# Second-layer input transposes: the last column pair of the updated residual moves from the tensor engine to 32×32 vector-engine transposes into the same PSUM bank

A Trainium2 kernel in raw Bass, reviewed for correctness before it was run.

## The reference

~~~python
import jax, jax.numpy as jnp
from jax import lax
import numpy as np
D_MODEL = 2048
BATCH = 1
SEQ = 256
DEPTH = 2
N_MIXERS = 2
N_HEADS = 16
HEAD_DIM = D_MODEL // N_HEADS
ATTN_WIDTH = N_HEADS * HEAD_DIM
MOBA_BLOCK = 256
MOBA_TOPK = 3
Q_CHUNK = 8
ROPE_THETA = 10000.0
CONV_WIDTH = D_MODEL
CONV_K = 31
RMS_EPS = 1e-6
LN_EPS = 1e-5
NEG = -1e30
N_ATTN_LAYERS = (DEPTH + 1) // 2
N_CONV_LAYERS = DEPTH // 2
kernel_name = "hybrid_moba_conformer_sandwich"
def rms_norm(x, g):
    xf = x.astype(jnp.float32)
    y = xf * lax.rsqrt(jnp.mean(xf * xf, axis=-1, keepdims=True) + RMS_EPS)
    return (y * g.astype(jnp.float32)).astype(x.dtype)
def layer_norm(x, g, b):
    xf = x.astype(jnp.float32)
    mu = jnp.mean(xf, axis=-1, keepdims=True)
    var = jnp.mean(jnp.square(xf - mu), axis=-1, keepdims=True)
    y = (xf - mu) * lax.rsqrt(var + LN_EPS)
    return (y * g.astype(jnp.float32) + b.astype(jnp.float32)).astype(x.dtype)
def apply_rope(t):
    s, d = t.shape[2], t.shape[3]
    half = d // 2
    inv_freq = 1.0 / (ROPE_THETA ** (jnp.arange(half, dtype=jnp.float32) * 2.0 / d))
    ang = jnp.arange(s, dtype=jnp.float32)[:, None] * inv_freq[None, :]
    cos, sin = jnp.cos(ang), jnp.sin(ang)
    tf = t.astype(jnp.float32)
    t1, t2 = tf[..., :half], tf[..., half:]
    return jnp.concatenate([t1 * cos - t2 * sin, t2 * cos + t1 * sin], axis=-1).astype(t.dtype)
def moba_attention(q, k, v):
    b, h, s, d = q.shape
    nb = -(-s // MOBA_BLOCK)
    pad = nb * MOBA_BLOCK - s
    kp = jnp.pad(k, ((0, 0), (0, 0), (0, pad), (0, 0)))
    vp = jnp.pad(v, ((0, 0), (0, 0), (0, pad), (0, 0)))
    k_blk = kp.reshape(b, h, nb, MOBA_BLOCK, d)
    v_blk = vp.reshape(b, h, nb, MOBA_BLOCK, d)
    k_mean = jnp.mean(k_blk.astype(jnp.float32), axis=3)
    scale = d ** -0.5
    q_blk = jnp.arange(s) // MOBA_BLOCK
    gate = jnp.einsum('bhsd,bhnd->bhsn', q.astype(jnp.float32), k_mean)
    past = jnp.arange(nb)[None, :] < q_blk[:, None]
    gate = jnp.where(past, gate, NEG)
    kk = min(MOBA_TOPK, nb)
    _, sel = lax.top_k(gate, kk)
    sel_valid = sel < q_blk[:, None]
    b_idx = jnp.arange(b)[:, None, None, None]
    h_idx = jnp.arange(h)[None, :, None, None]
    n_chunks = s // Q_CHUNK
    def chunk(c):
        start = c * Q_CHUNK
        qc = lax.dynamic_slice_in_dim(q, start, Q_CHUNK, axis=2)
        selc = lax.dynamic_slice_in_dim(sel, start, Q_CHUNK, axis=2)
        validc = lax.dynamic_slice_in_dim(sel_valid, start, Q_CHUNK, axis=2)
        j = start // MOBA_BLOCK
        k_own = lax.dynamic_index_in_dim(k_blk, j, axis=2, keepdims=False)
        v_own = lax.dynamic_index_in_dim(v_blk, j, axis=2, keepdims=False)
        k_sel = k_blk[b_idx, h_idx, selc]
        v_sel = v_blk[b_idx, h_idx, selc]
        s_own = jnp.einsum('bhqd,bhkd->bhqk', qc, k_own).astype(jnp.float32) * scale
        s_sel = jnp.einsum('bhqd,bhqnkd->bhqnk', qc, k_sel).astype(jnp.float32) * scale
        qpos = start + jnp.arange(Q_CHUNK)
        kpos = j * MOBA_BLOCK + jnp.arange(MOBA_BLOCK)
        s_own = jnp.where(kpos[None, :] <= qpos[:, None], s_own, NEG)
        s_sel = jnp.where(validc[..., None], s_sel, NEG)
        scores = jnp.concatenate(
            [s_own, s_sel.reshape(b, h, Q_CHUNK, kk * MOBA_BLOCK)], axis=-1)
        p = jax.nn.softmax(scores, axis=-1).astype(v.dtype)
        p_own = p[..., :MOBA_BLOCK]
        p_sel = p[..., MOBA_BLOCK:].reshape(b, h, Q_CHUNK, kk, MOBA_BLOCK)
        return (jnp.einsum('bhqk,bhkd->bhqd', p_own, v_own)
                + jnp.einsum('bhqnk,bhqnkd->bhqd', p_sel, v_sel))
    outs = lax.map(chunk, jnp.arange(n_chunks))
    return outs.transpose(1, 2, 0, 3, 4).reshape(b, h, s, d)
def moba_mixer(hn, w_in, w_out):
    b, s, _ = hn.shape
    proj = hn @ w_in
    q, k, v, z = jnp.split(proj, 4, axis=-1)
    to_heads = lambda t: t.reshape(b, s, N_HEADS, HEAD_DIM).transpose(0, 2, 1, 3)
    q, k, v = apply_rope(to_heads(q)), apply_rope(to_heads(k)), to_heads(v)
    o = moba_attention(q, k, v).transpose(0, 2, 1, 3).reshape(b, s, ATTN_WIDTH)
    return (o * jax.nn.silu(z)) @ w_out
def conformer_mixer(hn, w_in, b_in, w_dw, b_dw, ln_g, ln_b, w_out, b_out):
    proj = hn @ w_in
    ab = proj[..., :2 * CONV_WIDTH] + b_in
    z = proj[..., 2 * CONV_WIDTH:]
    a, g = jnp.split(ab, 2, axis=-1)
    u = a * jax.nn.sigmoid(g)
    u = lax.conv_general_dilated(
        u, w_dw[:, None, :].astype(u.dtype), window_strides=(1,),
        padding=((CONV_K - 1, 0),), dimension_numbers=('NWC', 'WIO', 'NWC'),
        feature_group_count=CONV_WIDTH) + b_dw
    u = jax.nn.silu(layer_norm(u, ln_g, ln_b))
    return (u * jax.nn.silu(z)) @ w_out + b_out
def setup_inputs(seed: int = 0) -> dict:
    key = jax.random.key(seed)
    ks = jax.random.split(key, 16)
    f32 = jnp.float32
    nrm = lambda k, shape, scale: jax.random.normal(k, shape, f32) * scale
    return {
        "x": nrm(ks[0], (BATCH, SEQ, D_MODEL), 1.0),
        "pre_norm_g": 1.0 + nrm(ks[1], (DEPTH, D_MODEL), 0.05),
        "post_norm_g": 1.0 + nrm(ks[2], (DEPTH, D_MODEL), 0.05),
        "attn_w_in": nrm(ks[3], (N_ATTN_LAYERS, D_MODEL, 4 * ATTN_WIDTH), D_MODEL ** -0.5),
        "attn_w_out": nrm(ks[4], (N_ATTN_LAYERS, ATTN_WIDTH, D_MODEL), ATTN_WIDTH ** -0.5),
        "conv_w_in": nrm(ks[5], (N_CONV_LAYERS, D_MODEL, 3 * CONV_WIDTH), D_MODEL ** -0.5),
        "conv_b_in": nrm(ks[6], (N_CONV_LAYERS, 2 * CONV_WIDTH), 0.02),
        "conv_w_dw": nrm(ks[7], (N_CONV_LAYERS, CONV_K, CONV_WIDTH), CONV_K ** -0.5),
        "conv_b_dw": nrm(ks[8], (N_CONV_LAYERS, CONV_WIDTH), 0.02),
        "conv_ln_g": 1.0 + nrm(ks[9], (N_CONV_LAYERS, CONV_WIDTH), 0.05),
        "conv_ln_b": nrm(ks[10], (N_CONV_LAYERS, CONV_WIDTH), 0.02),
        "conv_w_out": nrm(ks[11], (N_CONV_LAYERS, CONV_WIDTH, D_MODEL), CONV_WIDTH ** -0.5),
        "conv_b_out": nrm(ks[12], (N_CONV_LAYERS, D_MODEL), 0.02),
    }
def reference(x, pre_norm_g, post_norm_g, attn_w_in, attn_w_out, conv_w_in, conv_b_in,
              conv_w_dw, conv_b_dw, conv_ln_g, conv_ln_b, conv_w_out, conv_b_out):
    for i in range(DEPTH):
        hn = rms_norm(x, pre_norm_g[i])
        li = i // N_MIXERS
        if i % N_MIXERS == 0:
            y = moba_mixer(hn, attn_w_in[li], attn_w_out[li])
        else:
            y = conformer_mixer(hn, conv_w_in[li], conv_b_in[li], conv_w_dw[li], conv_b_dw[li],
                                conv_ln_g[li], conv_ln_b[li], conv_w_out[li], conv_b_out[li])
        x = x + rms_norm(y, post_norm_g[i])
    return x
_drawn_inputs = setup_inputs
def setup_inputs(seed=0):
    import zlib
    import numpy as np
    out = dict(_drawn_inputs(seed))
    spreads = {}
    factors = {'conv_b_in': 4.332, 'conv_ln_b': 4.847}
    for name, (base, spread) in spreads.items():
        noise = np.random.default_rng([zlib.crc32(name.encode()), seed]).standard_normal(out[name].shape)
        drawn = base * np.exp(spread * noise) if base else spread * noise
        out[name] = __import__('jax').numpy.asarray(drawn.astype(out[name].dtype))
    for name, factor in factors.items():
        out[name] = (out[name] * factor).astype(out[name].dtype)
    return out
~~~

## The kernel before

This version passed the check below.

Parts that the change does not touch are left out, as marked.

~~~python
import numpy as np
from contextlib import ExitStack
import concourse.bass as bass
from concourse import mybir
P = 128
SEQ = 256
D = 2048
MT = SEQ // P
KT = D // P
NCOL = 512
SL_K = 2
SLICES = KT // SL_K
RING = 4
LOADS = 4
G = 4
NG = D // NCOL
HALF = 64
TAPS = 31
PAD = TAPS - 1
UW = PAD + SEQ
SCALE = float(P) ** -0.5
RMS_EPS = 1e-6
LN_EPS = 1e-5
S_QKVZ = 0
S_OUT0 = S_QKVZ + 4 * NG * SLICES
S_AG = S_OUT0 + NG * SLICES
S_Z = S_AG + 2 * NG * SLICES
S_OUT1 = S_Z + NG * SLICES
V_PRE0, V_PRE1, V_BA, V_BG, V_BDW, V_LNG, V_LNB = range(0, 7 * KT, KT)
NPRE = 2 * KT
NVEC = 5 * KT
X_CHUNKS = ((0, 1), (1, 2), (2, 4), (4, 8), (8, 12), (12, KT))
ROW_SQUARES_AT = {9: (0, 1), 11: (2, 3)}
FIRST_MEAN_AT = 11
EVICT_Q = 11
FIRST_EVICT_Q, FIRST_TURN_Q = 12, 17
ROOT_AT = 27
STAT_AT = 25
ROWS_AT = (7, 9, 11, 23)
LEAD = 2
SPLIT_AFTER = ((), (), (), (3,), (4, 5), (6,), (7, 8), (9,))
FINE = 3
STAGED = 7
OUT_PARTS = ([slice(c, c + NCOL) for c in range(0, D, NCOL)],
             [slice(512, 1024), slice(1024, 1536), slice(1536, 1856), slice(1856, D)])
POOL_PARTS = [slice(0, 256), slice(256, 512)]
BLK = 32
BIASED_AT = {(0, 20): 1, (1, 14): 2, (2, 9): 3, (3, 5): 4, (4, 2): 5, (4, 26): 6, (5, 22): 7}
GLU_AT = {(0, 25): 1, (1, 19): 2, (2, 14): 3, (3, 10): 4, (4, 7): 5, (5, 1): 6, (5, 27): 7}
OUT1_ORDER = tuple([(n, k + i) for k in (0, 2, 4, 6) for n in (0, 1) for i in (0, 1)]
                   + [(n, i) for n in (2, 3) for i in range(SLICES)])
OUT1_LAST = (13, 15, 23, 31)
OUT1_POOL = 10
FINAL_AT = (0, 4, 8, 10)
SILU_AT = (1, 6)
OUT0_ORDER = tuple([(n, i) for n in (0, 1, 2) for i in range(6)] + [(n, i) for n in (0, 1, 2) for i in (6, 7)]
                   + [(3, i) for i in range(SLICES)])
OUT0_LAST = (19, 21, 23, 31)
OUT0_EVICT = (23, 25, 27)
TURN_Q, TURN_K = 15, 24
SCORES_AT = 26
TURN_P, VALUES_AT, GATE_ROWS_AT, TURN_U, SPLIT_U = 2, 4, 7, 8, 13
def build(nc, x, x_cols, vectors, tap_cols, post_g, w_in0, w_out0, w_in1, b_in, w_out1, b_out,
          rope_cos, rope_sin, identity, causal, out):
    f32, f32r = mybir.dt.float32, mybir.dt.float32r
    ALU, ACT, AX = mybir.AluOpType, mybir.ActivationFunctionType, mybir.AxisListType
    ctx = ExitStack()
    with ctx:
        def sem(name):
            return ctx.enter_context(nc.semaphore(name))
        arena = ctx.enter_context(nc.sbuf_tensor("arena", [P, 207 * 256], f32))
        KB = 1024
        base = nc.sbuf_base - 207 * KB
        def at(name, offset, shape, dt=f32):
            size = 4
            for n in shape[1:]:
                size *= n
            if dt == mybir.dt.bfloat16:
                size //= 2
            assert offset + size <= 207 * KB, name
            return nc.alloc_sbuf_tensor_at(name, shape, dt, offset=base + offset)
        raw = at("raw", 0, [P, LOADS, 4, NCOL])
        w_hi = at("w_hi", 32 * KB, [P, RING, SL_K, NCOL], f32r)
        w_lo = at("w_lo", 48 * KB, [P, RING, SL_K, NCOL], f32r)
        xrow = at("xrow", 64 * KB, [P, MT, D])
        A = 80 * KB
        xT_hi = at("xT_hi", A, [P, KT, SEQ], f32r)
        xT_lo = at("xT_lo", A + 16 * KB, [P, KT, SEQ], f32r)
        gpost0 = at("gpost0", A, [P, D])
        B = 112 * KB
        uT_hi = at("uT_hi", B, [P, KT, SEQ], f32r)
        uT_lo = at("uT_lo", B + 16 * KB, [P, KT, SEQ], f32r)
        x_col = at("x_col", B, [P, KT, SEQ])
        c_row = at("c_row", B, [P, MT, D])
        brow = at("brow", B + 16 * KB, [P, 2 * D])
        z_row1 = at("z_row1", B + 16 * KB, [P, MT, D])
        y1 = at("y1", B, [P, MT, D])
        zT = at("zT", B, [P, KT - G, SEQ])
        gpost1 = at("gpost1", A + 16 * KB, [P, D])
        bout = at("bout", A + 24 * KB, [P, D])
# ... lines 101 to 116 left out
        C = 176 * KB
# ... lines 118 to 148 left out
        acc = ctx.enter_context(nc.psum_tensor("acc", [P, 2, MT, NCOL], f32))
        X = [ctx.enter_context(nc.psum_tensor(f"X{i}", [P, NCOL], f32)) for i in range(4)]
# ... lines 151 to 155 left out
        first_lo = [sem(f"first_lo{i}") for i in range(RING)]
        first_used = [sem(f"first_used{i}") for i in range(RING)]
        rows_out = sem("rows_out")
        acc_read = sem("acc_read")
        tile_in = [sem(f"tile_in{i}") for i in range(2 * FINE - 2)]
        half_in = [sem(f"half_in{n}") for n in (1, 2, 3)]
        row_in = [sem(f"row_in{n}") for n in range(NG)]
        col_in = [sem(f"col_in{i}") for i in range(len(X_CHUNKS))]
        tile_xhi = [sem(f"tile_xhi{2 * h}") for h in range(FINE)]
        tile_xlo = sem("tile_xlo")
        tile_whi, tile_wlo = sem("tile_whi"), sem("tile_wlo")
        ident_in = sem("ident_in")
        vec_in = sem("vec_in")
        taps_in = sem("taps_in")
        rope_in = sem("rope_in")
        gpost0_in = sem("gpost0_in")
        bcast1_in = sem("bcast1_in")
        const_set = sem("const_set")
        xT_done = sem("xT_done")
        xhi_ready = sem("xhi_ready")
        xlo_ready = sem("xlo_ready")
        ssq_ready = sem("ssq_ready")
        ms_ready = sem("ms_ready")
        rms_ready = sem("rms_ready")
        rope_step = sem("rope_step")
        qT_ready, kT_ready = sem("qT_ready"), sem("kT_ready")
        s_done = sem("s_done")
        max_ready = sem("max_ready")
        negmax_ready = sem("negmax_ready")
        p_ready = sem("p_ready")
        pT_ready = sem("pT_ready")
        inv_ready = sem("inv_ready")
        pv_done = sem("pv_done")
        u_ready = sem("u_ready")
        uT_ready = sem("uT_ready")
        uhi_ready, ulo_ready = sem("uhi_ready"), sem("ulo_ready")
        sum_ready = sem("sum_ready")
        x1_ready = [sem("x1_ready0"), sem("x1_ready1")]
        agT_done = sem("agT_done")
        sig_ready = sem("sig_ready")
        pad_set = sem("pad_set")
        glu_ready = sem("glu_ready")
        bias_in = sem("bias_in")
        upad_ready = sem("upad_ready")
        tap_ready = sem("tap_ready")
        conv_step = sem("conv_step")
        conv_done = sem("conv_done")
        masked = sem("masked")
        cR_done = sem("cR_done")
        c_ready = sem("c_ready")
        bn_ready = sem("bn_ready")
        mv_ready = sem("mv_ready")
        var_ready = sem("var_ready")
        rstd_ready = sem("rstd_ready")
        stat_ready = sem("stat_ready")
        centred = sem("centred")
        norm_ready = sem("norm_ready")
        zT_done = sem("zT_done")
        z_turned = sem("z_turned")
        silu_ready = sem("silu_ready")
        t_ready = sem("t_ready")
        vhi_ready, vlo_ready = sem("vhi_ready"), sem("vlo_ready")
        y_ready = sem("y_ready")
        yg_ready = sem("yg_ready")
        o_ready = sem("o_ready")
        row0_done = sem("row0_done")
        part_ready = sem("part_ready")
        row1_done = sem("row1_done")
        biased_ready = sem("biased_ready")
        x1_copied = sem("x1_copied")
        scaled = sem("scaled")
        pool_out = sem("pool_out")
        pool_stored = sem("pool_stored")
        stored = sem("stored")
        ov = out.rearrange("b (m p) n -> p (b m) n", p=P)
        def conv_bank(e):
            return X[1 + e % 2]
        def out0_bank(n, m):
            return X[2 + m][:] if n == 2 else acc[:, n % 2, m]
# ... lines 235 to 249 left out
        def col_chunk(t):
            return next(i for i, (_, end) in enumerate(X_CHUNKS) if t < end)
        def units_T(h, m):
            return units(h, m) - SLICES
        def of_tile(t, even, pair, count):
# ... lines 255 to 263 left out
        def _(sp):
# ... lines 265 to 282 left out
            def row_load(n):
                c = slice(n * NCOL, (n + 1) * NCOL)
                sp.dma_start(xrow[:, :, c], xv[:, :, c]).then_inc(row_in[n], 16)
            col_load(0)
            w_load(0, 0, 0, tile_in[0])
# ... lines 288 to 359 left out
            def store(m, c, ready, count):
                sp.wait_ge(ready, count)
                sp.dma_start(ov[:, m, c], xrow[:, m, c]).then_inc(stored, 16)
            for i, c in enumerate(OUT_PARTS[0]):
                store(0, c, o_ready, i + 1)
# ... lines 365 to 370 left out
        def _(pe):
# ... lines 372 to 381 left out
            def slice_products(first, it, per, s, hi, lo, place=None, banks=None, pause=None):
# ... lines 383 to 395 left out
                last.then_inc(w_used[slot], 1)
            def pair_T(rows, bank, tile):
                for i in range(2):
                    for m in range(MT):
                        last = nc.tensor.transpose(bank[:, i * SEQ + m * P:i * SEQ + (m + 1) * P],
                                                   rows[:, m, (tile + i) * P:(tile + i + 1) * P], ident[:])
                return last
            def row_T(h, m):
                pe.wait_ge(x1_ready[m], h + 1)
                for i in range(2):
                    last = nc.tensor.transpose(X[h % 4][:, i * SEQ + m * P:i * SEQ + (m + 1) * P],
                                               xrow[:, m, (2 * h + i) * P:(2 * h + i + 1) * P], ident[:])
                last.then_inc(xT_done, 1)
            def acc_free(b):
                o = b - 2
# ... lines 411 to 416 left out
            def input_T(h):
                for m in range(MT):
                    pe.wait_ge(x1_ready[m], h + 1)
                pe.wait_ge(xlo_ready, units(h - 4, 1))
                pair_T(xrow, X[h % 4], 2 * h).then_inc(xT_done, 1)
            def staged_products(h):
                slot = h % RING
# ... lines 424 to 510 left out
                    values(NG - 1)
            last_slices = range(4 * SLICES - RING, 4 * SLICES)
            for s in last_slices:
                pe.wait_ge(lo_ready[s % RING], rounds(S_OUT0, 0, 0, s))
                last = row_products(S_OUT0, s, 0, uT_hi, uT_lo)
            last.then_inc(row0_done, 1)
            for s in last_slices:
                if s == last_slices[-1]:
                    pe.wait_ge(ulo_ready, NG)
                    pe.wait_ge(ident_in, 16)
                    row_T(0, 0)
                    row_T(1, 0)
                row_products(S_OUT0, s, 1, uT_hi, uT_lo).then_inc(w_used[s % RING], 1)
            acc_free(20)
            def first_rows(h, m):
                pe.wait_ge(first_lo[h], 1)
                pe.wait_ge(xlo_ready, units(h, m))
                last = row_products(S_AG, h, m, xT_hi, xT_lo)
                if m:
                    last.then_inc(first_used[h], 1)
            first_rows(0, 0)
            row_T(2, 0)
            first_rows(1, 0)
            row_T(3, 0)
            first_rows(2, 0)
            row_T(0, 1)
            first_rows(3, 0)
            row_T(1, 1)
            first_rows(0, 1)
            row_T(2, 1)
            first_rows(1, 1)
            row_T(3, 1)
            first_rows(2, 1)
            input_T(4)
            first_rows(3, 1)
            input_T(5)
            for h in range(RING, SLICES):
                pe.wait_ge(xlo_ready, units(h, 1))
                slice_products(S_AG, 0, 16, h, xT_hi, xT_lo)
                if h + 2 < SLICES:
                    input_T(h + 2)
            def conv_input_pair(h, buf, first):
                pe.wait_ge(glu_ready, h + 1)
                if not first:
                    pe.wait_ge(upad_ready, h)
                pair_T(ag_row[:, buf], X[0], 0).then_inc(agT_done, 1)
            def two_blocks(i, first):
                for s in range(SLICES if first else 0, 2 * SLICES):
                    if s % SLICES == 0:
                        if first:
                            acc_free(20 + s // SLICES)
                        else:
                            pe.wait_ge(rows_out, 20 + 2 * i + s // SLICES - 1)
                    slice_products(S_AG, i, 16, s, xT_hi, xT_lo)
                    if s == 3 and not first:
                        conv_input_pair(2 * i - 1, 1, False)
                    if s == (9 if first else 11):
                        conv_input_pair(2 * i, 0, first)
            two_blocks(0, True)
            with pe.Fori(1, NG) as i:
                two_blocks(i, False)
            def conv_rows(j):
                pe.wait_ge(conv_done, G * (j + 1))
                if j:
                    pe.wait_ge(c_ready, MT * j)
                else:
                    pe.wait_ge(upad_ready, 2 * NG)
                for m in range(MT):
                    for c in range(G):
                        last = nc.tensor.transpose(X[3 - 3 * m][:, c * P:(c + 1) * P],
                                                   cT[:, G * j + c, m * P:(m + 1) * P], ident[:])
                    last.then_inc(cR_done, 1)
            def statistics_wide():
                pe.wait_ge(rstd_ready, 1)
                for i, stat in enumerate((mv[:, :, 0], rstd)):
                    for m in range(MT):
                        last = nc.tensor.matmul(X[1][:, i * SEQ + m * P:i * SEQ + (m + 1) * P],
                                                stat[:, m:m + 1].to_broadcast([P, P]), ident[:],
                                                start=True, stop=True)
# ... lines 590 to 629 left out
                return last
            last_products(0).then_inc(row0_done, 1)
            pe.wait_ge(biased_ready, 1)
            last_products(1).then_inc(row1_done, 1)
        @block.scalar
        def _(act):
            def high(first, it, per, s):
                u = first // 2 + s // 2
                slot = s % RING
                if isinstance(it, int) and first + it == 0 and s in (2, 4, 6):
                    act.wait_ge(half_in[s // 2 - 1], 16)
                else:
                    act.wait_ge(raw_ready[u % LOADS], loaded(first, it, per, s))
                half = s % 2
                if apart(first, it, s):
                    nc.scalar.activation(w_first[s][0][:], raw[:, u % LOADS, 2 * half:2 * half + 2], ACT.Copy
                                         ).then_inc(first_hi[s], 1)
                    return
                if first or not isinstance(it, int) or it or s >= RING:
                    act.wait_ge(w_used[slot], rounds(first, it, per, s) - 1)
                nc.scalar.activation(w_hi[:, slot], raw[:, u % LOADS, 2 * half:2 * half + 2], ACT.Copy
                                     ).then_inc(hi_ready[slot], 1)
            def block_rows(first, it, per, s, dst, scale, func=ACT.Copy):
                act.wait_ge(w_used[RING - 1], rounds(first, it, per, s))
                par = ((first + s) // SLICES) % 2
                for m in range(MT):
                    last = nc.scalar.activation(dst[:, m], acc[:, par, m], func, scale=scale[:, m:m + 1])
                last.then_inc(rows_out, 1)
            def row_high(h, m):
                act.wait_ge(xT_done, units_T(h, m))
                if h == RING - 1:
                    act.wait_ge(acc_read, NG)
                for c in range(2):
                    t = 2 * h + c
                    last = nc.scalar.activation(
                        xT_hi[:, t, m * P:(m + 1) * P], X[h % 4][:, c * SEQ + m * P:c * SEQ + (m + 1) * P], ACT.Copy,
                        scale=vec[:, V_PRE1 + t:V_PRE1 + t + 1])
                last.then_inc(xhi_ready, 1)
            def input_high(n):
                act.wait_ge(xT_done, units_T(n, 1))
                for c in range(2):
                    t = 2 * n + c
                    last = nc.scalar.activation(
                        xT_hi[:, t], X[n % 4][:, c * SEQ:(c + 1) * SEQ], ACT.Copy,
                        scale=vec[:, V_PRE1 + t:V_PRE1 + t + 1])
                last.then_inc(xhi_ready, 1)
            def column_high(h):
                act.wait_ge(col_in[col_chunk(2 * h)], 16)
                for t in (2 * h, 2 * h + 1):
                    last = nc.scalar.activation(xT_hi[:, t], x_col[:, t], ACT.Copy,
                                                scale=vec[:, V_PRE0 + t:V_PRE0 + t + 1])
                last.then_inc(xhi_ready, 1)
            def squares(junk, row, m, n, before):
                if before:
                    act.wait_ge(ssq_ready, before)
                nc.scalar.activation(junk, row, ACT.Square, accum_out=ssq[:, m, n:n + 1]).then_inc(ssq_ready, 1)
            act.dma_start(vec[:], vectors).then_inc(vec_in, 16)
            a, b = X_CHUNKS[1]
            act.dma_start(x_col[:, a:b], x_cols[:, a:b]).then_inc(col_in[1], 16)
            act.wait_ge(const_set, 2)
            nc.scalar.activation(small[:, 112:114], m_half, ACT.Copy)
            act.wait_ge(vec_in, 16)
            def tile_high(t):
                h, c = t // 2, t % 2
                if t:
                    act.wait_ge(col_in[col_chunk(t)], 16)
                    nc.scalar.activation(xT_hi[:, t], x_col[:, t], ACT.Copy, scale=vec[:, V_PRE0 + t:V_PRE0 + t + 1]
                                         ).then_inc(xhi_ready if c else tile_xhi[h], 1)
                if t == 3:
                    act.wait_ge(raw_ready[0], 16)
                elif t == 5:
                    act.wait_ge(half_in[0], 16)
                else:
                    act.wait_ge(tile_in[t if t < 3 else 3], 16)
                nc.scalar.activation(w_hi[:, h, c], raw[:, t // 4, t % 4], ACT.Copy
                                     ).then_inc(hi_ready[h] if c else tile_whi, 1)
            for h in range(SLICES):
                if h < FINE:
                    tile_high(2 * h)
# ... lines 709 to 713 left out
            def first_squares(n):
                act.wait_ge(row_in[n], 16)
                for m in range(MT):
                    squares(junk0[:], xrow[:, m, n * NCOL:(n + 1) * NCOL], m, n, MT * n + m)
            for n in ROW_SQUARES_AT[SLICES + LEAD - 1]:
                first_squares(n)
# ... lines 720 to 771 left out
                    squares(junk1[:], out0_bank(n, m), m, n, 8 + MT * n + m)
                    if n == NG - 1 and m == 0:
                        row_high(0, 0)
                        row_high(1, 0)
                act.wait_ge(ssq_ready, 8 + MT * (n + 1))
                act.sem_inc(rows_out, 1)
            for s in range(4 * SLICES):
                high(S_OUT0, 0, 0, s)
                group_end(s, NG - 1)
                if s in OUT0_EVICT:
                    out0_squares(OUT0_EVICT.index(s))
                if s > 4 * SLICES - RING:
                    high(S_AG, 0, 16, s - (4 * SLICES - RING + 1))
            high(S_AG, 0, 16, RING - 1)
            out0_squares(NG - 1)
            def row_squares(n, m):
                act.wait_ge(x1_ready[m], 2 * n + 2)
                squares(junk2[:], xrow[:, m, n * NCOL:(n + 1) * NCOL], m, n, 16 + NG * m + n)
            row_high(2, 0)
            row_high(3, 0)
            row_squares(0, 0)
            row_high(0, 1)
            row_squares(1, 0)
            row_high(1, 1)
            row_squares(2, 0)
            row_high(2, 1)
            high(S_AG, 0, 16, RING)
            row_high(3, 1)
            high(S_AG, 0, 16, RING + 1)
            input_high(4)
            row_squares(3, 0)
            high(S_AG, 0, 16, RING + 2)
            input_high(5)
            row_squares(0, 1)
            high(S_AG, 0, 16, RING + 3)
            row_squares(1, 1)
            input_high(6)
            high(S_AG, 0, 16, SLICES)
            row_squares(2, 1)
            input_high(7)
            high(S_AG, 0, 16, SLICES + 1)
            row_squares(3, 1)
            def sigmoids(e):
                act.wait_ge(rows_out, 20 + e + 1)
                if e >= 2:
                    act.wait_ge(glu_ready, e - 1)
                nc.scalar.activation(sig[:, e % 2], ag_row[:, e % 2, :, SEQ:2 * SEQ], ACT.Sigmoid
                                     ).then_inc(sig_ready, 1)
            def first_taps(e):
                act.wait_ge(agT_done, e + 1)
                if e == 0:
                    act.wait_ge(pad_set, 1)
                    act.wait_ge(taps_in, 16)
                for c in range(2):
                    last = nc.scalar.activation(u_pad[:, 2 * e + c, PAD:UW], X[0][:, c * SEQ:(c + 1) * SEQ], ACT.Copy)
                last.then_inc(upad_ready, 1)
                act.wait_ge(upad_ready, e + 1)
                if e >= 2:
                    act.wait_ge(conv_done, 2 * (e - 1))
                for c in range(2):
                    t = 2 * e + c
                    last = nc.scalar.activation(conv_bank(e)[:, c * SEQ:(c + 1) * SEQ], u_pad[:, t, 0:SEQ], ACT.Identity,
                                                scale=taps[:, t:t + 1], bias=vec[:, V_BDW + t:V_BDW + t + 1])
                last.then_inc(tap_ready, 1)
            for s in range(SLICES + LEAD, 2 * NG * SLICES):
                high(S_AG, 0, 16, s)
                e, at = (s - SLICES) // SLICES, s % SLICES
                if at == (3 if e == 0 else 4):
                    sigmoids(e)
                if at == (5 if e == 0 else 7):
                    first_taps(e)
            def affine_silu(n):
                act.wait_ge(norm_ready, n + 1)
                for t in range(4 * n, 4 * n + 4):
                    last = nc.scalar.activation(cT[:, t], cT[:, t], ACT.Silu, scale=vec[:, V_LNG + t:V_LNG + t + 1],
                                                bias=vec[:, V_LNB + t:V_LNB + t + 1])
                last.then_inc(silu_ready, 1)
            def final_high(n):
                act.wait_ge(t_ready, n + 1)
# ... lines 851 to 877 left out
            def x1_to_banks():
                for n in range(1, NG):
                    nc.scalar.activation(X[n][:], xrow[:, 1, n * NCOL:(n + 1) * NCOL], ACT.Copy).then_inc(x1_copied, 1)
            def scaled_parts():
                act.wait_ge(rms_ready, 6)
# ... lines 883 to 885 left out
                for i, c in enumerate(POOL_PARTS):
                    act.wait_ge(pool_out, i + 1)
                    act.dma_start(ov[:, 1, c], xrow[:, 1, c]).then_inc(pool_stored, 16)
            for s in range(4 * SLICES):
                high(S_OUT1, 0, 0, s)
# ... lines 891 to 902 left out
        def _(dve):
# ... lines 904 to 914 left out
            def row_low(h, m):
# ... lines 916 to 922 left out
                last.then_inc(xlo_ready, 1)
            def input_low(n):
                dve.wait_ge(xhi_ready, units(n, 1))
                for c in range(2):
# ... lines 927 to 992 left out
            def turn(dst, row, a, done):
                for b in range(4):
                    last = nc.vector.transpose(
                        dst[b * BLK:(b + 1) * BLK].rearrange("p h (m c) -> p m h c", m=MT)
                        [:, :, :, a * BLK:(a + 1) * BLK],
                        row[a * BLK:(a + 1) * BLK].rearrange("p m (h c) -> p m h c", h=G)
                        [:, :, :, b * BLK:(b + 1) * BLK])
                last.then_inc(done, 1)
            def turn_probs(a):
                for b in range(4):
                    last = nc.vector.transpose(
                        pT[b * BLK:(b + 1) * BLK].rearrange("p h (i c) -> p (h i) c", i=3)
                        [:, :, a * BLK:(a + 1) * BLK],
                        probs[a * BLK:(a + 1) * BLK].rearrange("p h (i c) -> p (h i) c", i=3)
                        [:, :, b * BLK:(b + 1) * BLK])
                last.then_inc(pT_ready, 1)
            def inverse_sums(g):
# ... lines 1010 to 1044 left out
                        dve.wait_ge(rope_in, 48)
                    if not first:
                        group_end(s, g - 1)
                    turn_q = FIRST_TURN_Q if first else TURN_Q
                    if s in range(turn_q, turn_q + 4):
                        if s == turn_q:
                            dve.wait_ge(rope_step, 6 * g + 3)
                            if not first:
                                dve.wait_ge(s_done, G * g)
                        turn(qT, q_row, s - turn_q, qT_ready)
                    if s in range(TURN_K, TURN_K + 4):
                        if s == TURN_K:
                            dve.wait_ge(rope_step, 6 * g + 6)
                        turn(kT, k_row, s - TURN_K, kT_ready)
                    if s in (29, 30):
                        for h in (0, 1) if s == 29 else (2, 3):
                            maxima(g, h)
            group(0, True)
            with dve.Fori(1, NG) as g:
                group(g, False)
            def out0_rows(n, ms=(0, 1)):
                if n == 0:
                    dve.wait_ge(gpost0_in, 16)
                    for n_in in range(NG):
                        dve.wait_ge(row_in[n_in], 16)
                for m in ms:
                    dve.wait_ge(ssq_ready, 8 + MT * n + m + 1)
                    c = slice(n * NCOL, (n + 1) * NCOL)
                    last = nc.vector.tensor_tensor(y0[:, m, c], out0_bank(n, m), gpost0[:, c], ALU.mult)
                    if m == 1:
                        last.then_inc(acc_read, 1)
            for s in range(4 * SLICES):
                low(S_OUT0, 0, 0, s)
                group_end(s, NG - 1)
                if s in OUT0_EVICT:
                    out0_rows(OUT0_EVICT.index(s))
                if s > 4 * SLICES - RING:
                    low(S_AG, 0, 16, s - (4 * SLICES - RING + 1))
            low(S_AG, 0, 16, RING - 1)
            def mean_but_last(ready, count):
                dve.wait_ge(ssq_ready, ready)
                nc.vector.reduce_sum(mean_sum, ssq[:, :, 0:NG - 1], AX.X).then_inc(sum_ready, 1)
                dve.wait_ge(sum_ready, count)
                nc.vector.tensor_scalar(mean_part, mean_sum, 1.0 / D, RMS_EPS, ALU.mult, ALU.add
                                        ).then_inc(part_ready, 1)
            def mean_with_last(ready, part):
                dve.wait_ge(ssq_ready, ready)
                dve.wait_ge(part_ready, part)
                nc.vector.scalar_tensor_tensor(out=mean_sq, in0=ssq[:, :, NG - 1], scalar=1.0 / D, in1=mean_part,
                                               op0=ALU.mult, op1=ALU.add).then_inc(ms_ready, 1)
            mean_but_last(14, 2)
            def residual(c, r, y, done):
                for m in range(MT):
                    last = nc.vector.scalar_tensor_tensor(
                        out=xrow[:, m, c], in0=y[:, m, c], scalar=rms[r][:, m:m + 1], in1=xrow[:, m, c],
                        op0=ALU.mult, op1=ALU.add)
                last.then_inc(done, 1)
            def row_mean(m):
                dve.wait_ge(ssq_ready, 15 + m)
                dve.wait_ge(part_ready, 1)
                nc.vector.scalar_tensor_tensor(out=mean_sq[:, m:m + 1], in0=ssq[:, m, NG - 1:NG], scalar=1.0 / D,
                                               in1=mean_part[:, m:m + 1], op0=ALU.mult, op1=ALU.add
                                               ).then_inc(ms_ready, 1)
            def row_residual(m, hs):
                for h in hs:
                    c = slice(h * SEQ, (h + 1) * SEQ)
                    nc.vector.scalar_tensor_tensor(
                        out=xrow[:, m, c], in0=y0[:, m, c], scalar=rms[1][:, m:m + 1], in1=xrow[:, m, c],
                        op0=ALU.mult, op1=ALU.add).then_inc(x1_ready[m], 1)
            row_mean(0)
            out0_rows(NG - 1, (0,))
            dve.wait_ge(rms_ready, 2)
            row_residual(0, range(6))
            row_low(0, 0)
            row_low(1, 0)
            row_mean(1)
            out0_rows(NG - 1, (1,))
            dve.wait_ge(rms_ready, 3)
            row_residual(1, (0,))
            row_low(2, 0)
            row_residual(1, (1, 2, 3))
            row_low(3, 0)
            row_residual(1, (4, 5))
            row_low(0, 1)
            dve.wait_ge(acc_read, NG)
            row_residual(0, (6, 7))
            row_low(1, 1)
            row_residual(1, (6, 7))
            row_low(2, 1)
            row_low(3, 1)
            for h in range(RING, SLICES):
                input_low(h)
            for m in range(MT):
                dve.wait_ge(x1_ready[m], SLICES)
            dve.wait_ge(first_used[RING - 1], 1)
            nc.vector.memset(u_pad[:, :, 0:PAD], 0.0).then_inc(pad_set, 1)
            mean_of_parts(24, 3)
            dve.wait_ge(pad_set, 1)
            def rows_biased(e):
                dve.wait_ge(w_used[RING - 1], rounds(S_AG, 0, 16, SLICES * e + SLICES - 1))
                if e == 0:
                    dve.wait_ge(rms_ready, 4)
                    dve.wait_ge(bias_in, 16)
                    dve.wait_ge(taps_in, 16)
                if e >= 2:
                    dve.wait_ge(agT_done, e - 1)
                b = brow[:].rearrange("p (h c) -> p h c", h=2)[:, :, e * SEQ:(e + 1) * SEQ]
                for m in range(MT):
                    last = nc.vector.scalar_tensor_tensor(
                        out=ag_row[:, e % 2, m].rearrange("p (h c) -> p h c", h=2),
                        in0=acc[:, (S_AG // SLICES + e) % 2, m].rearrange("p (h c) -> p h c", h=2),
                        scalar=rms[2][:, m:m + 1], in1=b, op0=ALU.mult, op1=ALU.add)
                last.then_inc(rows_out, 1)
            def glu(e):
                dve.wait_ge(sig_ready, e + 1)
                a = ag_row[:, e % 2, :, 0:SEQ]
                nc.vector.tensor_tensor(a, a, sig[:, e % 2], ALU.mult).then_inc(glu_ready, 1)
            def conv_tap(h, c, k):
                part = conv_bank(h)[:, c * SEQ:(c + 1) * SEQ]
                last = k == TAPS - 1
                tile = 2 * h + c
                if k == 1:
                    dve.wait_ge(tap_ready, h + 1)
                else:
                    dve.wait_ge(conv_step, h * 2 * (TAPS - 2) + 2 * (k - 2) + c + 1)
                nc.vector.scalar_tensor_tensor(
                    out=cT[:, tile] if last else part, in0=u_pad[:, tile, k:k + SEQ],
                    scalar=taps[:, tile + k * KT:tile + k * KT + 1], in1=part, op0=ALU.mult, op1=ALU.add
                    ).then_inc(conv_done if last else conv_step, 1)
            rows_biased(0)
            glu(0)
            for h in range(SLICES):
                for k in range(1, TAPS):
                    for c in range(2):
# ... lines 1179 to 1278 left out
            def last_residual(m, c):
                nc.vector.scalar_tensor_tensor(
                    out=xrow[:, m, c], in0=yg1[:, m, c], scalar=rms[3][:, m:m + 1], in1=xrow[:, m, c],
                    op0=ALU.mult, op1=ALU.add).then_inc(o_ready, 1)
            def last_mean(ready, m):
# ... lines 1284 to 1298 left out
            for c in OUT_PARTS[1]:
                n = c.start // NCOL
                dve.wait_ge(x1_copied, n)
                nc.vector.scalar_tensor_tensor(
                    out=xrow[:, 1, c], in0=yg1[:, 1, c], scalar=rms[3][:, 1:2], in1=X[n][:, c.start - n * NCOL:c.stop - n * NCOL],
                    op0=ALU.mult, op1=ALU.add).then_inc(o_ready, 1)
        @block.gpsimd
        def _(pool):
# ... lines 1307 to 1362 left out
            for i, c in enumerate(POOL_PARTS):
                pool.wait_ge(scaled, i + 1)
                nc.gpsimd.tensor_tensor(xrow[:, 1, c], yg1[:, 1, c], xrow[:, 1, c], ALU.add).then_inc(pool_out, 1)
_ROPE_THETA = 10000.0
def kernel(x, pre_norm_g, post_norm_g, attn_w_in, attn_w_out, conv_w_in, conv_b_in, conv_w_dw, conv_b_dw,
# ... lines 1368 to 1386 left out
    for name, value in ins.items():
        a = np.ascontiguousarray(value)
        arrays[f"in_{name}"] = a
        args[name] = nc.dram_tensor(f"in_{name}", a.shape, mybir.dt.from_np(a.dtype), kind="ExternalInput").ap()
    args["out"] = nc.dram_tensor("out", (1, SEQ, D), mybir.dt.float32, kind="ExternalOutput").ap()
# ... lines 1392 to 1395 left out
~~~

## The change

The change takes the transpose of the last two 128-column tiles of x1 off the tensor engine, which is busy with the first products of the second layer. The vector engine turns those columns block by block, straight from `xrow` into bank `X[3]`, in the layout that `input_T(7)` used to leave there. The work is spread by `X1_TURNS`: turn 0 before `input_low(4)`, turn 1 before `input_low(5)`, turns 2 and 3 before `input_low(6)`. A new semaphore, `x1_turned`, tells the scalar engine when the bank is complete, and the split into high and low halves then goes on as before.

~~~diff
--- before.py
+++ after.py
@@ -57,8 +57,9 @@
                    + [(3, i) for i in range(SLICES)])
 OUT0_LAST = (19, 21, 23, 31)
 OUT0_EVICT = (23, 25, 27)
 TURN_Q, TURN_K = 15, 24
+X1_TURNS = ((0,), (1,), (2, 3), ())
 SCORES_AT = 26
 TURN_P, VALUES_AT, GATE_ROWS_AT, TURN_U, SPLIT_U = 2, 4, 7, 8, 13
 def build(nc, x, x_cols, vectors, tap_cols, post_g, w_in0, w_out0, w_in1, b_in, w_out1, b_out,
           rope_cos, rope_sin, identity, causal, out):
@@ -191,8 +192,9 @@
         uhi_ready, ulo_ready = sem("uhi_ready"), sem("ulo_ready")
         sum_ready = sem("sum_ready")
         x1_ready = [sem("x1_ready0"), sem("x1_ready1")]
         agT_done = sem("agT_done")
+        x1_turned = sem("x1_turned")
         sig_ready = sem("sig_ready")
         pad_set = sem("pad_set")
         glu_ready = sem("glu_ready")
         bias_in = sem("bias_in")
@@ -546,9 +548,9 @@
             input_T(5)
             for h in range(RING, SLICES):
                 pe.wait_ge(xlo_ready, units(h, 1))
                 slice_products(S_AG, 0, 16, h, xT_hi, xT_lo)
-                if h + 2 < SLICES:
+                if h + 2 < SLICES - 1:
                     input_T(h + 2)
             def conv_input_pair(h, buf, first):
                 pe.wait_ge(glu_ready, h + 1)
                 if not first:
@@ -665,9 +667,10 @@
                         xT_hi[:, t, m * P:(m + 1) * P], X[h % 4][:, c * SEQ + m * P:c * SEQ + (m + 1) * P], ACT.Copy,
                         scale=vec[:, V_PRE1 + t:V_PRE1 + t + 1])
                 last.then_inc(xhi_ready, 1)
             def input_high(n):
-                act.wait_ge(xT_done, units_T(n, 1))
+                if n < SLICES - 1:
+                    act.wait_ge(xT_done, units_T(n, 1))
                 for c in range(2):
                     t = 2 * n + c
                     last = nc.scalar.activation(
                         xT_hi[:, t], X[n % 4][:, c * SEQ:(c + 1) * SEQ], ACT.Copy,
@@ -807,8 +810,9 @@
             row_squares(1, 1)
             input_high(6)
             high(S_AG, 0, 16, SLICES)
             row_squares(2, 1)
+            act.wait_ge(x1_turned, 4)
             input_high(7)
             high(S_AG, 0, 16, SLICES + 1)
             row_squares(3, 1)
             def sigmoids(e):
@@ -1080,8 +1084,17 @@
                     out0_rows(OUT0_EVICT.index(s))
                 if s > 4 * SLICES - RING:
                     low(S_AG, 0, 16, s - (4 * SLICES - RING + 1))
             low(S_AG, 0, 16, RING - 1)
+            def turn_last_columns(a):
+                bank = X[(SLICES - 1) % 4]
+                for b in range(4):
+                    last = nc.vector.transpose(
+                        bank[b * BLK:(b + 1) * BLK].rearrange("p (h m c) -> p m h c", h=2, m=MT)
+                        [:, :, :, a * BLK:(a + 1) * BLK],
+                        xrow[a * BLK:(a + 1) * BLK, :, (SLICES - 1) * SEQ:D].rearrange("p m (h c) -> p m h c", h=2)
+                        [:, :, :, b * BLK:(b + 1) * BLK])
+                last.then_inc(x1_turned, 1)
             def mean_but_last(ready, count):
                 dve.wait_ge(ssq_ready, ready)
                 nc.vector.reduce_sum(mean_sum, ssq[:, :, 0:NG - 1], AX.X).then_inc(sum_ready, 1)
                 dve.wait_ge(sum_ready, count)
@@ -1131,12 +1144,14 @@
             row_low(1, 1)
             row_residual(1, (6, 7))
             row_low(2, 1)
             row_low(3, 1)
-            for h in range(RING, SLICES):
-                input_low(h)
             for m in range(MT):
                 dve.wait_ge(x1_ready[m], SLICES)
+            for h in range(RING, SLICES):
+                for a in X1_TURNS[h - RING]:
+                    turn_last_columns(a)
+                input_low(h)
             dve.wait_ge(first_used[RING - 1], 1)
             nc.vector.memset(u_pad[:, :, 0:PAD], 0.0).then_inc(pad_set, 1)
             mean_of_parts(24, 3)
             dve.wait_ge(pad_set, 1)
~~~

## The check

The check is the build for the chip, then a run in the instruction-level simulator with its race detector on. The run must end, and the outputs must be finite and agree with the reference within bounds. The ways it can end:

A. it passes
B. a data race: two accesses to the same memory (SBUF, PSUM or DRAM) that nothing orders, a PSUM bank conflict among them
C. a semaphore race: a wait that different increments can meet, or an increment or clear that is not ordered with a wait and can change what the wait sees
D. deadlock or hang: instructions wait on each other for ever, whether the build finds the cycle, the simulator stops, or the run times out
E. NaN or inf turns up in an output or on the way
F. wrong values: finite, but they differ from the reference by more than the check allows
G. a read of memory that was never written or still holds another tile's data, or an access out of bounds
H. the build refuses the kernel: no space, an operand or instruction that the hardware rules do not allow, or a check of the builder such as low-precision accumulation
I. the chip stops the program with an error

## The review, before the run

**Bank X[3], earlier users.** The bank `X[(SLICES - 1) % 4]` is `X[3]`.
- Its previous tenant is pair h=3. PE writes it in `row_T(3, 1)`, ACT reads it in `row_high(3, 1)` after `xT_done`, and DVE reads it in `row_low(3, 1)` after `xhi_ready`.
- The first `turn_last_columns(0)` comes after `row_low(3, 1)` in the DVE stream. The PE write and the ACT read are therefore ordered before it through `xT_done` and `xhi_ready`.
- The old `input_T(7)` also waited for `xlo_ready` at `units(3, 1)`. The new code has no such wait between DVE's own read in `row_low(3, 1)` and DVE's write.
- That is write-after-read on one in-order engine, where the later write cannot overtake the earlier read. The hazard the Trainium skill's page "VectorE: DVE Perf Modes" measures on one engine is read-after-write, which is a different case. This place deserves the least trust, because it rests on the race detector accepting engine order for such a pair.

**Bank X[3], new users.**
- ACT reads after `act.wait_ge(x1_turned, 4)`. Each call increments once, on the last of its four transposes, and `X1_TURNS` names a = 0, 1, 2, 3 once each, so the total is exactly 4.
- Putting the increment on only the last of four transposes is what `turn` already does.
- DVE's read in `input_low(7)` follows `xhi_ready` from `input_high(7)`. The same-engine read-after-write is thereby closed through ACT.
- `conv_rows` next writes X[3], after `conv_done`, which DVE signals later. `conv_bank` uses only X[1] and X[2], and `conv_input_pair` uses X[0].
- While DVE turns, PE writes `acc`, X[0], X[1] and X[2], so no bank is shared.

**Source.** The turns read `xrow[..., 1792:2048]` for both m. The moved waits `dve.wait_ge(x1_ready[m], SLICES)` now stand before them. The increments are 6+2 = 8 for m=0 and 1+3+2+2 = 8 for m=1. ACT and PE only read `xrow` in this window.

**Layout.** The output view `"p (h m c) -> p m h c"` puts an element at column h·256 + m·128 + c, which is `pair_T`'s `i*SEQ + m*P`.
- Block (a, b) moves x[32a+j, m, 1792+128h+32b+i] to partition 32b+i, token 32a+j.
- Both views are [32, 2, 2, 32]. The sixteen transposes cover all 128×512 words, so nothing is read unwritten.
- The output steps (128, 256, 1) have the same form as those in `turn`. The input has three free dimensions that do not merge, which is still within the rank already used on the output side.

**Dtype and placement.** Source and bank are both fp32, and the skill's PSUM page lets VectorE write 4-byte dtypes there. The conv taps already write PSUM from DVE. The transpose has one SBUF input, so the two-input quadrant hang does not apply.

**Counts.**
- `xT_done` now ends at 11, not 12. `input_high(7)` no longer waits on it, and the other visible waits ask for at most `units_T(6, 1)` = 11.
- `xhi_ready` and `xlo_ready` keep their increments in the same order.
- PE's loop now issues `input_T(6)` at h=4 and nothing more.

**Deadlock.**
- The turns for a = 2 and 3 follow `input_low(5)`, which needs `input_high(5)`. ACT runs that before it waits on `x1_turned`.
- ACT's `high(S_AG, 0, 16, SLICES)` needs PE's slice 4. That slice needs `input_low(4)`, which comes after turn 0 only.
- No cycle exists.

**Lost transitive order.** `input_low(7)` no longer implies that PE finished slice 5. The `u_pad` memset still waits on `first_used[RING - 1]` and is still behind slice 4 through ACT. Slices 5 to 7 read `w_hi`, `w_lo` and `xT`, which lie elsewhere.

**Numerics.** A transpose only moves values, so results should match the PE path.

**Residual doubts.** The detector may object to the unwaited same-engine reuse of X[3]. An omitted line may wait for the twelfth `xT_done`. The build may dislike a DVE transpose whose output is in PSUM.

Chances: A 71%, B 15%, C 2%, D 3%, E 1%, F 3%, G 1%, H 4%, I 0%.

Forecast: A

## The result

The version failed with a data race.

~~~text
RaceCondition: Single-core race (core 0)
WRITE(X3) without proper synchronization with prior op READ(X3) which is DVE instruction #593, but this WRITE is only synchronized with DVE instructions through #590.
Prior Instruction I-5170 : DVE TensorScalarPtr wait:S[xhi_ready]>=16 out=[dt.float32r@xT_lo_54_set+1664:[[4096, 128], [1, 128]]] in=[dt.float32@X3_set+128:[[512, 128], [1, 128]], dt.float32@vec_88_set+22:[[112, 128], [1, 1]], dt.float32@xT_hi_53_set+1664:[[4096, 128], [1, 128]]] op0=AluOpType.mult reverse0=False op1=AluOpType.subtract reverse1=False apply_transpose=False is_tensor_scalar_addr=False is_scalar_tensor_tensor=True is_tensor_tensor_scan=False negate_second_output=False 
Current Instruction I-5174 : DVE StreamTranspose wait:S[x1_ready1]>=8 out=[dt.float32@X3_set:[[512, 32], [128, 2], [256, 2], [1, 32]]] in=[dt.float32@xrow_52_set+1792:[[4096, 32], [2048, 2], [128, 2], [1, 32]]] 
~~~

## The repair

A later version passed the same check. Against the failing version:

~~~diff
--- before.py
+++ after.py
@@ -1141,18 +1141,19 @@
             row_low(0, 1)
             dve.wait_ge(acc_read, NG)
             row_residual(0, (6, 7))
             row_low(1, 1)
             row_residual(1, (6, 7))
             row_low(2, 1)
             row_low(3, 1)
             for m in range(MT):
                 dve.wait_ge(x1_ready[m], SLICES)
+            dve.wait_ge(xlo_ready, units(3, 1))
             for h in range(RING, SLICES):
                 for a in X1_TURNS[h - RING]:
                     turn_last_columns(a)
                 input_low(h)
             dve.wait_ge(first_used[RING - 1], 1)
             nc.vector.memset(u_pad[:, :, 0:PAD], 0.0).then_inc(pad_set, 1)
             mean_of_parts(24, 3)
             dve.wait_ge(pad_set, 1)
             def rows_biased(e):
~~~

## Why

**The fault.** Inside one engine, VectorE reads bank `X[3]` in `row_low(3, 1)` and then writes it in `turn_last_columns(0)`, and no semaphore wait covers that read.

**The two instructions in the message.**
- The prior one reads `X3_set+128`, scales by `vec_88_set+22` and writes `xT_lo_54_set+1664`. With 256 columns per tile, 1664 = 6·256 + 128, so this is tile 6, m = 1. The index 22 is `V_PRE1 + 6`, since `V_PRE1` is 16. This is the c = 0 half of `row_low(3, 1)`.
- The current one is a `StreamTranspose` from `xrow_52_set+1792` into `X3_set`. Its 32 partitions with offset 0 are a = 0, b = 0, the first transpose of `turn_last_columns(0)`.
- The write covers columns 128 to 159 for h = 0, m = 1, on partitions 0 to 31. The read covers columns 128 to 255 on all partitions. They overlap.

**Why "through #590".** The last wait ahead of the write is `x1_ready1 >= 8`. Its eighth increment comes from the h = 7 trip of `row_residual(1, (6, 7))`. Two instructions of `row_low(2, 1)` follow, then the first of `row_low(3, 1)`. If that first one is #593, the `row_residual` instruction is #590. The moved waits prove that `x1` is complete. They say nothing about the two `row_low` calls that come after the residual.

**How the order was lost.** Before the change, `input_T(7)` on PE filled this bank. It ran `pe.wait_ge(xlo_ready, units(h - 4, 1))`, which for h = 7 is `units(3, 1)`, signalled by `row_low(3, 1)`. The change moved the writer to VectorE and did not carry that wait along.

**How far it reaches.** Only this one report is shown, so it gives no verdict on the other turns.
- By the code, turn 1 follows `input_low(4)`. That call depends, through `input_high(4)`, on `input_T(4)`, which PE issues before `first_rows(3, 1)`. The highest `xlo_ready` count that PE has waited for by then is `units(2, 1)` = 15, in `first_rows(2, 1)`, so the sixteenth `xlo_ready` is not covered there either.
- Turns 2 and 3 follow `input_low(5)`. PE issues `input_T(5)` after `first_rows(3, 1)`, whose wait for `units(3, 1)` does cover it.

**The repair.** The single added line, `dve.wait_ge(xlo_ready, units(3, 1))`, stands before the loop of turns. The value is 16: eight units of the first layer and eight of `row_low`. The `last.then_inc(xlo_ready, 1)` of `row_low(3, 1)` supplies the sixteenth.
- The wait thus orders both reads of that call before every turn, and it restores the condition `input_T(7)` had.
- It cannot deadlock on its own, because the increment comes from an earlier instruction of the same stream.
- Everything else in the diff is context. The later version passed the same check.

In terms of declared order this is a full cure, because the missing edge now exists. The evidence does not settle whether the unwaited order could ever have produced wrong data, because no outputs of the failing version are shown.

## On a chip

Harm on a chip is not shown. The Trainium skill's page "VectorE: DVE Perf Modes" measures stale data for a same-engine read-after-write with no semaphore, whereas this is a write-after-read, for which nothing shown gives a measurement. The same page also says a Vector instruction that is not held may start before the previous one has drained, so safety is not established either.

## The review in hindsight

The review named the exact place and the exact missing wait, then chose another letter. It wrote: "The new code has no such wait between DVE's own read in `row_low(3, 1)` and DVE's write." It also said that this place deserved the least trust.

The wrong step is the next one: "That is write-after-read on one in-order engine, where the later write cannot overtake the earlier read." This assumed that program order on one engine counts as synchronization for the race detector, and no line of code was brought to support it. It was right that the skill's measured read-after-write hazard is a different case, but that difference does not show a write-after-read to be ordered.

The kernel itself argues against that. `squares` runs `act.wait_ge(ssq_ready, before)` between ACT instructions that write the same `junk` buffer. After its own memset VectorE runs `dve.wait_ge(pad_set, 1)`, and `conv_tap` waits on `conv_step`, which VectorE itself increments. None of these is a write-after-read alone, but they show same-engine reuse ordered by semaphores in this kernel and not left to program order. With the removed `xlo_ready` wait already in hand, B deserved more than the 15% it got.

The layout and the count of four on `x1_turned` were worked through, and the repair changed neither.

## What to carry to other kernels

When a write to a buffer moves to another engine, list every wait the old writer made and show where each one is now enforced. A wait that covers the buffer's last reader, directly or through another engine, or an explicit drain is still needed when that reader is on the new writer's own engine: the race detector here did not accept program order for a VectorE read followed by a VectorE write. Check which instruction each remaining wait really reaches, since a wait met by an earlier increment does not by itself cover the instructions after that increment.
